# A change to a kernel

A Trainium2 kernel in raw Bass. Each change is traced through the code before it is run; then its result is given, and at the end why.

## The inputs

From the reference program:

~~~python
D_MODEL = 1024
BATCH = 1
SEQ = 512
DEPTH = 2
GRID_W = 64
CTX_LEN = 256
QBLK = 128
ROPE_THETA = 10000.0
EPS = 1e-6
POOL_GROUPS = 4
POOL_CH = 64
POOL_DIM = POOL_GROUPS * POOL_CH
POOL_WINDOWS = (2, 4, 8, 16)
HEAD_DIM = 64
GQA_HEADS = 12
GQA_KV_HEADS = 4
GQA_GROUP = GQA_HEADS // GQA_KV_HEADS
GQA_Q_DIM = GQA_HEADS * HEAD_DIM
GQA_KV_DIM = GQA_KV_HEADS * HEAD_DIM
L0_IN = POOL_DIM + GQA_Q_DIM + 2 * GQA_KV_DIM
L0_MIX = POOL_DIM + GQA_Q_DIM
MLA_HEADS = 8
MLA_NOPE = 64
MLA_ROPE = 32
MLA_QK = MLA_NOPE + MLA_ROPE
MLA_V = 64
MLA_Q_LORA = 384
MLA_KV_LORA = 256
NA_HEADS = 8
NA_HEAD_DIM = 64
NA_DIM = NA_HEADS * NA_HEAD_DIM
NA_ROWS = 8
NA_COLS = 16
L1_IN = MLA_Q_LORA + MLA_KV_LORA + MLA_ROPE + 3 * NA_DIM
L1_MIX = MLA_HEADS * MLA_V + NA_DIM
FFN_DIM = -(-8 * D_MODEL // (3 * 256)) * 256
DEPTH_2 = 1
N_HEADS = D_MODEL // HEAD_DIM
N_MOBA = N_HEADS // 4
N_FOX = (N_HEADS - N_MOBA) // 2
N_DIL = N_HEADS - N_MOBA - N_FOX
N_ALIBI = N_MOBA + N_DIL
def setup_inputs(seed=0):
    out = dict(first_inputs(seed))
    for name, value in second_inputs(seed + 1).items():
        if name != "x":
            out[name + "_2"] = value
    return out
def setup_inputs(seed=0):
    import zlib
    import numpy as np
    out = dict(_drawn_inputs(seed))
    spreads = {}
    factors = {'l0_norm_mix': 3.039,
     'l0_pool_scale': 3.076,
     'l0_q_gain': 8.0,
     'l0_k_gain': 8.0,
     'l1_norm_mix': 6.691,
     'l1_mla_q_a_gain': 8.0,
     'l1_mla_kv_a_gain': 4.081,
     'l1_mla_q_gain': 8.0,
     'l1_mla_k_gain': 8.0,
     'l1_na_q_gain': 8.0,
     'l1_na_k_gain': 8.0,
     'l1_na_rpb': 8.0,
     'attn_norm_2': 2.983,
     'q_gain_2': 6.324,
     'k_gain_2': 6.273,
     'out_gain_2': 37.494,
     'mlp_norm_2': 10.606}
    for name, (base, spread) in spreads.items():
        noise = np.random.default_rng([zlib.crc32(name.encode()), seed]).standard_normal(out[name].shape)
        drawn = base * np.exp(spread * noise) if base else spread * noise
        out[name] = jnp.asarray(drawn.astype(out[name].dtype))
    for name, factor in factors.items():
        out[name] = (out[name] * factor).astype(out[name].dtype)
    return out
~~~

## The kernel

This version passes the check below. Parts that the changes do not touch are left out, as marked.

~~~python
from contextlib import ExitStack
import numpy as np
import concourse.bass as bass
from concourse import mybir
ALU = mybir.AluOpType
ACT = mybir.ActivationFunctionType
F32 = mybir.dt.float32
F32R = mybir.dt.float32r
AX_X = mybir.AxisListType.X
P = 128
D = 1024
KD = D // P
# ... lines 13 to 32 left out
def shape_tables():
    p = np.arange(P)
    same64 = (p[:, None] // HD == p[None, :] // HD)
    mats = np.zeros((P, 7, P), np.float32)
# ... lines 37 to 62 left out
    for g, w in enumerate(POOL_W):
        for lo_t, n in ((0, TX), (TX, TC)):
            t = np.arange(n)
            cnt = np.clip(t - w // 2 + w, 0, n) - np.clip(t - w // 2, 0, n)
# ... lines 67 to 90 left out
def build(nc, A, out):
    with ExitStack() as ctx:
        def sb(name, shape, dt=F32):
            return ctx.enter_context(nc.sbuf_tensor(name, shape, dt))
        def sem(name):
            return ctx.enter_context(nc.semaphore(name))
# ... lines 97 to 111 left out
        mats = sb("mats", [P, 6, P])
# ... lines 113 to 117 left out
        cs = sb("cs", [P, KD, 32])
# ... lines 119 to 127 left out
        G = [ctx.enter_context(nc.psum_tensor(f"G{i}", [P, 1024], F32)) for i in range(4)]
# ... lines 129 to 133 left out
        af, bf = plain_a[:], plain_b[:]
        def part(base, at, *dims):
            n = int(np.prod(dims))
            v = base[:, at:at + n]
            if len(dims) == 1:
                return v
            return v.rearrange("p (a b) -> p a b", a=dims[0])
        ident, ones_d, blk64, ones_q, ones_kv, rot64 = (mats[:, i, :] for i in range(6))
        halves = vrow[:, 0, :]
        q0T, k0T = part(bf, 0, 6, T), part(bf, 6 * T, 2, T)
        PB = 8 * T
        UPW = 8 + TX + 8 + 8 + TC + 8
        upad, ptmp = part(bf, PB, 2, UPW), part(bf, PB + 2 * UPW, 2, UPW)
        dT = part(bf, PB + 4 * UPW, 2, T)
        nrm0, rsm0 = part(bf, PB + 2 * T, T), part(bf, PB + 3 * T, 6, P)
        v0 = part(vreg, 0, 6, GKV * HD)
        nqT, nkT = part(bf, 0, 4, TX), part(bf, 4 * TX, 4, T)
        nv = part(bf, 5120, 6, NAH * HD)
        ckvn, cqn = part(bf, 8192, 2, T), part(bf, 9728, 3, TX)
        mqT, mkT = part(af, 0, MH, TX), part(af, MH * TX, MH, T)
        o1 = part(af, 10240, 4, TX)
        mvx, mvc = part(bf, 10240, 4, 512), part(vreg, 0, 2, 512)
        tab_a, tab_b = part(af, 4096, 4, 768), part(af, 0, 4, 512)
        namask, rpb_rows = ssq[:], arow[:].rearrange("p a b -> p (a b)").rearrange("p (a b) -> p a b", a=4)
        ot12, nrm2 = rope, vreg[:, 1024:1024 + TX]
        craw = part(vreg, 0, 3, TX)
        krbuf = ssq
        invb, invt = ssq[:, 0:TX], stat[:, 2, 0:16]
        krr, krsq = part(ssq, 0, 6, MROPE), part(ssq, 192, 6, MROPE)
        krt = [part(ssq, 384 + 128 * i, 4, MROPE) for i in range(2)]
        krb, krs = ssq[:, 640:646], ssq[:, 648:654]
        tcos, tsin = (part(rope[:, 0, :], 128 * i, 4, MROPE) for i in range(2))
        rgain = [rope[:, 0, 256 + MROPE * i:256 + MROPE * i + MROPE] for i in range(2)]
        cosg = [part(rope[:, 1, :], 256 * i, 4, MROPE) for i in range(2)]
        sing = [part(rope[:, 1, :], 256 * i + 128, 4, MROPE) for i in range(2)]
        wkv1 = rt[:].rearrange("p a b -> p (a b)")
        kvraw = part(bf, 5120, 2, T)
        q2T, k2T, v2 = part(bf, 0, 8, TX), part(bf, 4096, 8, TX), part(bf, 8192, 4, D)
        ot3 = part(af, 0, 2, TX)
        foxtab = af[:, 1024:1024 + 7680].rearrange("p (a b c) -> p a b c", a=3, b=2)
        slopetab = [rt, part(af, 8704, 2, TX)]
        band0, sel = part(af, 9728, TX), part(af, 10240, N_FOX, P)
        diag3, ssg3 = part(af, 11008, TX), part(af, 11520, TX)
# ... lines 177 to 182 left out
        nrm3 = part(bf, 4096, KD, TX)
        fhi = big_b[:, 0:4096].rearrange("p (k t) -> p k t", k=KD)
        flo = big_b[:, 4096:8192].rearrange("p (k t) -> p k t", k=KD)
        gsig = part(vreg, 0, 3, TX)
# ... lines 187 to 193 stand in the diff
            def __init__(self, tiles):
                self.tiles = tiles
            def __getitem__(self, at):
                return self.tiles[at[1]][:, at[2]]
# ... lines 198 to 221 left out
        unit_done = sem("unit_done")
        aux_done = sem("aux_done")
        gfree = [sem(f"gfree{i}") for i in range(4)]
        plan = {}
        cnt = {"r": 0, "u": 0, "g": 0, "a": 0}
# ... lines 227 to 229 left out
        def use_ring(n_dmas=1):
            r = cnt["r"]
            cnt["r"] += 1
            before = ring_total[r - RING] if r >= RING else 0
            ring_total.append(before + 16 * n_dmas)
            return r
        def plan_unit(key, split=True, n_dmas=1, r=None):
# ... lines 237 to 239 left out
            if split:
                u = cnt["u"]
                cnt["u"] += 1
                unit_ring.append(r)
            plan[key] = (u, r, cnt["g"])
            cnt["g"] += 1
        def plan_aux(key, group=None):
            if group is None:
                group = cnt["g"]
                cnt["g"] += 1
            plan[key] = (cnt["a"], group)
            cnt["a"] += 1
            return group
        def plan_ada(l, i):
            for q in range(4):
                plan_unit(("ada", l, i, q), split=False)
                if q:
                    cnt["g"] -= 1
                    plan["ada", l, i, q] = plan["ada", l, i, q][:2] + (cnt["g"] - 1,)
# ... lines 259 to 262 left out
        for i in (1, 2):
            for q in range(4):
                plan["ada", 0, i, q] = (None, None, cnt["g"])
            cnt["g"] += 1
# ... lines 267 to 277 left out
        def plan_inputs(st, units, vts, sums, two=(), ada=(), deferred=None):
            seq = []
            open_group = None
            early = None
            for n in range(len(units) + 2):
                if n < len(units):
                    plan_unit((st, "U", n), True, 2 if n in two else 1, early)
                    early = None
                    seq.append(("U", n))
                if n == 1 and deferred is not None:
                    plan_aux(("spread", deferred), plan_aux(("norm", deferred)))
# ... lines 289 to 295 stand in the diff
                if n - 1 in vts:
                    plan_aux((st, "V", n - 1))
                    seq.append(("V", n - 1))
                if n - 1 in sums:
                    open_group = plan_aux((st, "S", n - 1), None if sums[n - 1]["start"] else open_group)
                    seq.append(("S", n - 1))
                if n - 2 in sums and sums[n - 2]["rope"]:
                    plan_aux((st, "R", n - 2))
                    seq.append(("R", n - 2))
            plan[st, "seq"] = seq
# ... lines 306 to 327 left out
        LAST_GAIN = (0, 3)
        ADA_IN0 = [LAST_GAIN, None] + [(0, 4 + i) for i in range(8)]
        ADA_WOUT0 = [(1, i) for i in range(7)]
        ADA_DOWN0 = [None] + [(1, 7 + i) for i in range(5)]
        plan_inputs("in0", L0_COLS, L0_V, S0, two=L0_Q, ada=ADA_IN0)
        plan_aux(("pool", 0))
        plan_aux(("pool", 1))
        def plan_square(key, ada=()):
            early = None
            n_dmas = 5 if key == ("wout", 0) else 1
            for m in range(KD):
                plan_unit(key + (m,), n_dmas=n_dmas, r=early)
                early = None
                if 0 < m <= len(ada) and ada[m - 1]:
                    plan_aux(("adaT",) + ada[m - 1])
                if m < len(ada) and ada[m]:
                    early = use_ring(n_dmas)
                    plan_ada(*ada[m])
# ... lines 346 to 460 left out
        class Pairs:
            def __init__(self, st, units, per, lag, banks, wide, spread):
# ... lines 463 to 469 left out
                for un in units:
# ... lines 471 to 474 left out
                    for g in range(len(groups)):
                        if g % 3 == 1:
                            n_dve += 1
                            self.by.append(("ptd", n_dve))
                        else:
                            n_act += 1
                            self.by.append(("pta", n_act))
                    self.act.append(n_act)
                    self.dve.append(n_dve)
                self.base.append(len(self.by))
# ... lines 485 to 489 left out
            def bank(self, key):
                b = self.use[key] % 2
                return G[3][:, 512 * b:512 * b + 512]
            def scores(self, n, h):
                b = 512 * (n % 2) if self.banks == 2 else 0
                return G[h][:, b:b + self.units[n]["w"]]
# ... lines 496 to 549 left out
            if 3 <= n < PA3.n + 3:
                PA3.take(("pv", n - 3))
        PH = {}
        def stage_sems(st, *names):
            for n in names:
# ... lines 555 to 561 stand in the diff
        stage_sems("norm5", "inv")
        stage_sems("latent", "hi", "lo")
        stage_sems("lat", "wkv", "cos", "gain", "table", "krsq", "step", "square", "ss", "std", "tok", "vcopy")
        stage_sems("att2", "rpb0", "rpb1", "mask", "table")
        stage_sems("fin", "x", "copy", "out")
# ... lines 567 to 587 left out
        stage_sems("att3", "slope", "foxtab", "cumrow", "foxrow", "rowfree", "square", "added", "gsum", "gcopy", "gstd",
# ... lines 589 to 593 left out
        def when(what, count):
            return PH[what], count + BASE.get(what, 0)
        def product_of(key, j=0):
            u, r, _ = plan[key]
            if r is None:
                return PH["set", "staged"], key[2]
# ... lines 600 to 609 left out
            eng.sem_inc(gfree[group_of(key) % 4], 1)
        def ps(key, n=T, rows=P):
            return G[group_of(key) % 4][0:rows, 0:n]
        block = ctx.enter_context(nc.Block())
        @block.sync
# ... lines 615 to 621 stand in the diff
                r = plan["ada", l, i, q][1]
                if r >= RING:
                    sp.wait_ge(raw_free[r % RING], r // RING)
                sp.dma_start(raw[:, r % RING].rearrange("p (a b) c -> p a (b c)", a=2),
                             w[:, 2 * q:2 * q + 2, 512 * i:512 * i + 512]).then_inc(landed[r % RING], 16)
            with nc.allow_non_contiguous_dma(reason="small vectors"):
                def rows_of(name, width=P):
                    return A[name].rearrange("(a p) -> a p", p=width)
                two = lambda name, w: A[name].rearrange("a (b p) -> (a b) p", p=w)
                sp.dma_start(ident, A["mats"][:, 0]).then_inc(PH["set", "cond"], 16)
                sp.wait_ge(*when(("set", "zero"), 1))
                for key, src in (("c", two("c", P)), ("c_ctx", rows_of("c_ctx"))):
                    sp.dma_start(vrow[VC[key]:VC[key] + KD, 1, :], src).then_inc(PH["set", "cond"], 16)
                for q in range(RING):
                    load_ada(0, 0, q)
                sp.dma_start(ones_d, A["mats"][:, 1]).then_inc(PH["set", "ones"], 16)
                for q in range(4):
                    load_staged(1, q)
                at = 0
                for name in ("l0_ada_b", "l0_norm_mix", "l0_norm_ffn", "l1_ada_b", "l1_norm_mix", "l1_norm_ffn"):
                    n = A[name].shape[0] // P
                    sp.dma_start(vrow[at:at + n, 0, :], rows_of(name)).then_inc(PH["set", "rows"], 16)
                    at += n
                for key, src in (("an2", two("attn_norm_2", P)),
# ... lines 646 to 648 left out
                                 ("q2", A["q_gain_2"].rearrange("a (b c) d -> (a b) (c d)", c=2)),
                                 ("k2", A["k_gain_2"].rearrange("a (b c) d -> (a b) (c d)", c=2))):
                    n = src.shape[0]
                    sp.dma_start(vrow[VC[key]:VC[key] + n, 1, :], src).then_inc(PH["set", "rows"], 16)
                for key, name in (("q0", "l0_q_gain"), ("k0", "l0_k_gain"), ("nq", "l1_na_q_gain"), ("nk", "l1_na_k_gain")):
                    for i in range(2):
                        sp.dma_start(vrow[VC[key]:VC[key] + 1, 1, HD * i:HD * i + HD],
                                     A[name].rearrange("(a p) -> a p", a=1)).then_inc(PH["set", "rows"], 16)
                for key, name in (("mq", "l1_mla_q_gain"), ("mk", "l1_mla_k_gain")):
                    sp.dma_start(vrow[VC[key]:VC[key] + 1, 1, 0:HD],
# ... lines 659 to 665 stand in the diff
                if r >= RING:
                    sp.wait_ge(raw_free[r % RING], r // RING + j)
                at = 0
                for src, width in blocks:
                    ins = sp.dma_start(raw[:, r % RING, 0:rows, at:at + width], src)
                    ins.then_inc(landed[r % RING], 16)
                    at += width
            def ada(l, i):
                for q in range(4):
                    load_ada(l, i, q)
# ... lines 676 to 684 stand in the diff
                def tile(m):
                    if key == ("wout", 0):
                        paired_rows(m)
                        return
                    load(plan[key + (m,)][1], [(w[:, :, P * m:P * m + P], P)], rows=rows)
                for m in range(KD):
                    if not (0 < m <= len(ada_groups) and ada_groups[m - 1]):
                        tile(m)
                    if m < len(ada_groups) and ada_groups[m]:
                        tile(m + 1)
                        ada(*ada_groups[m])
            def paired_rows(m):
                r = plan["wout", 0, m][1]
                cols = slice(P * m, P * m + P)
                heads = A["l0_w_out"][POOL_ROWS:, :].rearrange("(g h j p) n -> h p g j n", g=2, h=2, j=3)
                if r >= RING:
                    sp.wait_ge(raw_free[r % RING], r // RING)
                sp.dma_start(raw[:, r % RING, 0:2, :], columns("l0_w_out")[:, 0:2, cols]).then_inc(landed[r % RING], 16)
                for h in range(2):
                    for g in range(2):
                        sp.dma_start(raw[HD * h:HD * h + HD, r % RING, 2 + 3 * g:5 + 3 * g, :],
                                     heads[h][:, g, :, cols]).then_inc(landed[r % RING], 16)
            def relative_rows(t):
                with nc.allow_non_contiguous_dma(reason="small table"):
                    for head in (2 * t, 2 * t + 1):
                        for r in range(TX // GRID):
                            src = bass.AP(pad_dram.tensor, (head * 15 + 7 - r) * 47, [[1, 16], [47, 8], [1, 32]])
                            sp.dma_start(rpb_rows[16 * r:16 * r + 16, head % 4].rearrange("p (a b) -> p a b", a=8),
                                         src).then_inc(PH["att2", f"rpb{t % 2}"], 16)
            def square_matrix(name, l):
                w = columns(name) if len(A[name].shape) == 2 else A[name].rearrange("a (k p) n -> p (a k) n", p=P)
                r0 = plan["wout", l, 0][1]
                with sp.Fori(0, 2) as j:
                    for b in range(4):
                        load(r0 + b, [(w[:, :, bass.ds((j * 4 + b) * P, P)], P)], j)
            def ffn(l, ups, down, chunks):
                for c, (f0, nf) in enumerate(chunks):
                    r0 = plan["up", l, c, 0][1]
                    per = 4 // len(ups)
                    with sp.Fori(0, nf // per) as j:
# ... lines 725 to 731 left out
                    with sp.Fori(0, 2) as j:
# ... lines 733 to 738 left out
            sp.wait_ge(*when(("in0", "rotated"), 8))
            sp.dma_start(wkv1, wkv[:, 1, :]).then_inc(PH["lat", "wkv"], 16)
            inputs("in1", "l1_w_in", L1_COLS)
            for i, (w, width) in enumerate(((wq[:, 0], 768), (wq[:, 1], 768), (wq[:, 2], 768), (wkv[:, 0], 1024))):
                r = LATW[i]
                sp.wait_ge(raw_free[r % RING], r // RING)
                sp.dma_start(raw[:, r % RING].rearrange("p a b -> p (a b)")[:, 0:width],
# ... lines 746 to 748 left out
            for t in (2, 3):
                sp.wait_ge(*when(("att2", "table"), 2 * (t - 1)))
# ... lines 751 to 755 left out
            up2 = A["w_up_2"].rearrange("a (k p) n -> p (a k) n", p=P)
            down2 = A["w_down_2"].rearrange("a (k p) n -> p (a k) n", p=P)
            ffn(2, [up2], down2, FF2_CHUNKS)
            for t in range(4):
                sp.wait_ge(*when(("fin", "copy"), t + 1))
                sp.dma_start(out[0, P * t:P * t + P, :], ostage[:, t, :]).then_inc(PH["fin", "out"], 16)
            sp.wait_ge(*when(("fin", "out"), 64))
        @block.gpsimd
        def _(pool):
            pool.memset(vrow[:, 1, :], 0.0).then_inc(PH["set", "zero"], 1)
            pool.memset(cs[:], 0.0).then_inc(PH["set", "cszero"], 1)
# ... lines 767 to 769 left out
            with nc.allow_non_contiguous_dma(reason="small table"):
                pool.dma_start(zrow[0:NAH * 15, :], A["l1_na_rpb"].rearrange("h r c -> (h r) c")).then_inc(PH["set", "padrow"], 16)
            pool.wait_ge(*when(("set", "padrow"), 16))
            pool.tensor_copy(zpad[0:NAH * 15, 8:39], zrow[0:NAH * 15, ::-1]).then_inc(PH["set", "pad"], 1)
# ... lines 774 to 939 left out
        def _(act):
# ... lines 941 to 954 left out
            def ada(l, i):
                act.wait_ge(*product_of(("ada", l, i, 3)))
                turn = i + 12 * l
                if turn >= 2:
                    act.wait_ge(*auxiliary(("adaT", (turn - 2) // 12, (turn - 2) % 12)))
                key = ("ada", l, i, 3)
                release(act.activation(arow[:, turn % 2, :], G[group_of(key) % 4][:, 0:512], ACT.Copy), key)
# ... lines 962 to 1191 left out
            def ffn(l, chunks, ranges, last_i):
# ... lines 1193 to 1195 left out
                for c, (f0, nf) in enumerate(chunks):
# ... lines 1197 to 1200 left out
                    def gated_turn(j):
                        for b in range(4):
# ... lines 1203 to 1205 left out
                            if b % 2 == 0:
# ... lines 1207 to 1209 left out
                                act.activation(qr[:, b // 2, 0:n], G[g][:, 0:n], ACT.Silu).then_inc(PH[sems, "act"], 1)
# ... lines 1211 to 1246 left out
                    for m in range(KD):
# ... lines 1248 to 1251 left out
                        if l == 0 and last and m < len(ADA_DOWN0) and ADA_DOWN0[m]:
                            ada(*ADA_DOWN0[m])
# ... lines 1254 to 1258 left out
            act.dma_start(xtok[:, 0:4, :], A["x"].rearrange("a (t p) d -> p (a t) d", p=P)).then_inc(PH["set", "xload"], 16)
            act.dma_start(xtok[:, 4:6, :], A["ctx"].rearrange("a (t p) d -> p (a t) d", p=P)).then_inc(PH["set", "cload"], 16)
            act.wait_ge(*auxiliary("cond"))
            act.wait_ge(*when(("set", "cszero"), 1))
            act.activation(cs[:, :, 0], ps("cond")[:, 0:KD], ACT.Silu)
            act.activation(cs[:, :, 1], ps("cond")[:, KD:2 * KD], ACT.Silu).then_inc(PH["set", "silu"], 1)
# ... lines 1265 to 1270 left out
            for t in range(6):
                if t == 4:
                    act.wait_ge(*when(("set", "cload"), 16))
                ins = act.activation(bf[:, D * t:D * t + D], xtok[:, t, :], ACT.Square, accum_out=stat[:, 2, t:t + 1])
# ... lines 1275 to 1278 left out
            ada(0, 0)
            ada(0, 1)
# ... lines 1281 to 1285 left out
                act.sem_inc(PH["set", "xact"], 1)
            act.wait_ge(*auxiliary("vec"))
            act.dma_start(halves[0:12], A["mats"][0:12, 6]).then_inc(PH["set", "halves"], 16)
            ada(0, 2)
# ... lines 1290 to 1300 left out
            ada(*LAST_GAIN)
# ... lines 1302 to 1304 left out
            with nc.allow_non_contiguous_dma(reason="small vectors"):
                act.dma_start(rope[:], A["rope"][:, 0:2]).then_inc(PH["set", "tables"], 16)
                act.dma_start(dT, A["icnt"]).then_inc(PH["set", "icnt"], 16)
                act.dma_start(bfox[:], A["b_forget_2"].rearrange("a b -> b a")).then_inc(PH["set", "b"], 16)
                act.wait_ge(*when(("set", "poolz"), 1))
                for g in range(4):
                    o = HD * (g % 2)
                    act.dma_start(poolw[o:o + HD, g // 2, o:o + HD], A["l0_pool_w"][g]).then_inc(PH["set", "poolw"], 16)
            def pool_tile(i):
                def f(key):
                    g = ps(key)
                    act.activation(upad[:, i, 8:8 + TX], g[:, 0:TX], ACT.Copy)
                    ins = act.activation(upad[:, i, 24 + TX:24 + T], g[:, TX:T], ACT.Copy)
                    release(ins, key)
                return f
            inputs("in0", S0, L0_V, 12, {n: pool_tile(i) for i, n in enumerate(L0_POOL)}, ada_groups=ADA_IN0)
            for i in range(2):
                key = ("pool", i)
# ... lines 1323 to 1329 left out
            act.dma_start(rope[:, 0, 0:256], A["tokrope"]).then_inc(PH["lat", "cos"], 16)
            for i, name in enumerate(("l1_mla_q_gain", "l1_mla_k_gain")):
                act.dma_start(rgain[i], bass.AP(A[name].tensor, HD, [[0, P], [1, MROPE]])).then_inc(PH["lat", "gain"], 16)
# ... lines 1333 to 1341 left out
            act.dma_start(namask, A["namask"].rearrange("p a b -> p (a b)")).then_inc(PH["att2", "mask"], 16)
# ... lines 1343 to 1347 left out
            act.dma_start(band12[:], A["band"][:, 1:3, 0:TX]).then_inc(PH["set", "band"], 16)
# ... lines 1349 to 1367 left out
            act.dma_start(band0, A["band"][:, 0, 0:TX]).then_inc(PH["set", "tri"], 16)
            act.dma_start(sel[0:N_FOX], A["sel"]).then_inc(PH["set", "tri"], 16)
            act.dma_start(tri, A["band"][:, 3, 3 * P:4 * P]).then_inc(PH["set", "tri"], 16)
# ... lines 1371 to 1374 left out
        def _(pe):
            def take_group(g):
                if g >= 4:
                    pe.wait_ge(gfree[g % 4], g // 4)
            def unit(key, rhi, rlo, ranges, k_tiles=KD, j=0, h_ready=None, between={}):
# ... lines 1380 to 1383 left out
                for k in range(k_tiles):
                    if h_ready is not None:
                        pe.wait_ge(*when(h_ready[:2], k + 1 + (h_ready[2] if len(h_ready) > 2 else 0)))
                    for t0, w in ranges:
                        o = G[g % 4][:, t0:t0 + w]
# ... lines 1389 to 1395 left out
            def first_units(keys, ranges_of, h_ready, rhs=(hhi, hlo), order=range(KD), after=0, between={}):
                for key in keys:
                    _, r, g = plan[key]
                    pe.wait_ge(raw_free[r % RING], r // RING + 1)
                    take_group(g)
                steps = [(at, i) for at in range(KD - 2) for i in range(len(keys))]
                steps += [(at, i) for i in range(len(keys)) for at in range(KD - 2, KD)]
                for at, i in steps:
# ... lines 1404 to 1406 left out
                    for t0, w in ranges_of(i):
                        o = G[g % 4][:, t0:t0 + w]
# ... lines 1409 to 1415 left out
            def ada(l, i):
                g = plan["ada", l, i, 0][2]
                take_group(g)
                for q in range(4):
                    r = plan["ada", l, i, q][1]
                    pe.wait_ge(landed[r % RING], ring_total[r])
                    w = raw[:, r % RING].rearrange("p (a b) c -> p a (b c)", a=2)
                    for k in range(2):
                        cg = 2 * (q % 2) + k
# ... lines 1425 to 1430 stand in the diff
                key = ("ada", l, i, 3)
                pe.wait_ge(gfree[group_of(key) % 4], group_of(key) // 4 + 1)
                pe.wait_ge(*when(("set", "adasel"), 1))
                take_group(g)
                for b in range(4):
                    mm = pe.matmul(G[g % 4][:, 2 * b:2 * b + 2], arow[:, turn % 2, P * b:P * b + P], adasel[:],
                                   start=True, stop=True)
                aux(mm)
            def latent_rows():
# ... lines 1440 to 1443 left out
                for n in range(LAT + 2):
                    if n < LAT:
                        a, g = plan["lat", "rows", n]
                        take_group(g)
# ... lines 1448 to 1451 left out
                        for k, w in enumerate(weights):
                            for t0 in range(0, width, 512):
                                t1 = min(t0 + 512, width)
                                mm = pe.matmul(G[g % 4][:, t0:t1], x[:, k], w[:, t0:t1], start=k == 0,
                                               stop=k == len(weights) - 1)
                        aux(mm)
                    if n >= 2:
                        a, g = plan["lat", "turn", n - 2]
                        take_group(g)
                        pe.wait_ge(*when(("lat", "tok"), n - 1))
                        for h in range(MH):
                            mm = pe.transpose(G[g % 4][0:MQK, P * h:P * h + P], tokens_of(n - 2)[:, h], ident)
                        aux(mm)
            def latent_key_rows():
                a, g = plan["lat", "kr"]
                take_group(g)
                pe.wait_ge(*when(("in1", "kr"), 1))
                for t in range(6):
                    mm = pe.transpose(G[g % 4][:, MROPE * t:MROPE * t + MROPE], krbuf[HD:MQK, P * t:P * t + P],
# ... lines 1471 to 1474 left out
            def norm(i, n):
                a, g = plan["norm", i]
                pe.wait_ge(*when((f"res{i}", "ssq"), KD))
                take_group(g)
                for t in range(n // P):
                    mm = pe.matmul(G[g % 4][:, t:t + 1], ssq[:, P * t:P * t + P], ones_d[:, 0:1], start=True, stop=True)
                aux(mm)
                a, g = plan["spread", i]
                take_group(g)
                pe.wait_ge(*when((f"norm{i}", "diag"), 1))
                for t0 in range(0, n, 512):
                    w = min(512, n - t0)
                    mm = pe.matmul(G[g % 4][:, t0:t0 + w], ones_d, rsb[:, 0, t0:t0 + w], start=True, stop=True)
                aux(mm)
            def mean_squares(i):
                a, g = plan["norm", i]
                pe.wait_ge(*when((f"res{i}", "ssq"), KD))
                take_group(g)
                for t in range(4):
                    mm = pe.matmul(G[g % 4][:, t:t + 1], ssq[:, P * t:P * t + P], ones_d[:, 0:1], start=True, stop=True)
                aux(mm)
            def spread_roots(i):
                a, g = plan["spread", i]
                pe.wait_ge(*when((f"norm{i}", "diag"), 1))
                aux(pe.matmul(G[g % 4][:, 0:TX], ones_d, rsb[:, 0, 0:TX], start=True, stop=True))
            def late_norm(i):
                return {2: lambda: mean_squares(i), KD - 1: lambda: spread_roots(i)}
            def inputs(st, sums, vts, rhs, n_units, ranges_of, h_ready=None, deferred=None):
                vs = sorted(vts)
                for op, n in plan[st, "seq"]:
                    if op in ("A", "AT"):
                        if n != LAST_GAIN:
                            (ada if op == "A" else ada_turn)(*n)
                        continue
                    if op == "U":
                        if deferred is not None and n < 2:
# ... lines 1511 to 1518 stand in the diff
                    a, g = plan[st, op, n]
                    if op == "V":
                        i = vs.index(n)
                        pe.wait_ge(*when((st, "vcopy"), i + 1))
                        take_group(g)
                        tiles = 4 if st == "in2" else 6
                        for t in range(tiles):
                            mm = pe.transpose(G[g % 4][:, P * t:P * t + P], tmp[:, i % 2, P * t:P * t + P], ident)
                    elif op == "S":
                        it = sums[n]
                        pe.wait_ge(*when((st, "square"), it["s"] + 1))
                        if it["start"]:
                            take_group(g)
                        for t0 in range(0, it["n"], 512):
                            w = min(512, it["n"] - t0)
                            mm = pe.matmul(G[g % 4][:, t0:t0 + w], it["mat"], sq[:, it["s"] % 2, t0:t0 + w],
                                           start=it["start"], stop=it["stop"])
                    else:
                        it = sums[n]
                        pe.wait_ge(*when((st, "normed"), normed_before(sums, it["s"] + 1)))
                        take_group(g)
                        mm = pe.matmul(G[g % 4][:, 0:TX], rot64, it["dst"][:, 0:TX], start=True, stop=True)
# ... lines 1541 to 1561 left out
            def pair_turn(C, n, g):
# ... lines 1563 to 1569 left out
                for i, (h, j) in enumerate(C.groups[n][g]):
                    at = 512 * (u % 2) + P * i
                    mm = pe.transpose(G[2][:, at:at + P], C.probs(n, h)[:, P * j:P * j + P], ident)
# ... lines 1573 to 1659 left out
            def square(key, rhs, ranges, k_tiles=KD, ada_groups=(), first_ready=None):
                for m in range(KD):
                    unit(key + (m,), rhs[0], rhs[1], ranges, k_tiles=k_tiles, h_ready=first_ready if m == 0 else None)
                    if 0 < m <= len(ada_groups) and ada_groups[m - 1]:
                        ada_turn(*ada_groups[m - 1])
                    if m < len(ada_groups) and ada_groups[m]:
                        ada(*ada_groups[m])
            def wout(l, rhs, ranges):
                square(("wout", l), rhs, ranges, ada_groups=ADA_WOUT0 if l == 0 else ())
            def ffn(l, chunks, ranges, h_ready):
                per = 4 if l == 2 else 2
                tiles = 0
                for c, (f0, nf) in enumerate(chunks):
# ... lines 1673 to 1678 left out
                    elif c == 0:
# ... lines 1680 to 1696 left out
            aux(pe.transpose(G[g % 4][:, 0:2 * KD], vrow[0:2 * KD, 1, :], ident[0:2 * KD, 0:2 * KD]))
            pe.wait_ge(*when(("set", "silu"), 1))
            def turn_tokens(m):
                a, g = plan["xin", m]
                take_group(g)
# ... lines 1702 to 1717 stand in the diff
            for m in range(4):
                turn_tokens(m)
            ada_staged(1)
            for m in range(4, KD):
# ... lines 1722 to 1725 left out
            take_group(g)
            for t0, w in X_CTX:
                mm = pe.matmul(G[g % 4][:, t0:t0 + w], ones_d, rsb[:, 0, t0:t0 + w], start=True, stop=True)
# ... lines 1729 to 1731 left out
            take_group(g)
            pe.transpose(G[g % 4][:, 0:P], vrow[:, 0, :], ident)
            aux(pe.transpose(G[g % 4][:, P:P + VROWS2], vrow[0:VROWS2, 1, :], ident[0:VROWS2, 0:VROWS2]))
            ada_turn(0, 0)
            ada_staged(2)
            ada_turn(0, 1)
            ada_turn(0, 2)
# ... lines 1739 to 1741 left out
            for i in range(2):
                a, g = plan["pool", i]
                take_group(g)
                for t0, w in X_CTX:
                    mm = pe.matmul(G[g % 4][:, t0:t0 + w], poolw[:, i, :], dT[:, i, t0:t0 + w], start=True, stop=True)
# ... lines 1747 to 1789 left out
            for t in range(4):
                a, g = plan["xout", t]
                take_group(g)
# ... lines 1793 to 1796 left out
        def _(dve):
            dve_step = PH["set", "steps"]
            chain = [0]
            def mark(ins):
                chain[0] += 1
                return ins.then_inc(dve_step, 1)
# ... lines 1803 to 1941 left out
            def pair_copies(C, n):
                if 0 <= n < C.n and len(C.groups[n]) > 1:
# ... lines 1944 to 1948 left out
                    dve.tensor_copy(C.turned(n)[:, 512:512 + w],
                                    G[2][:, 512 * (u % 2):512 * (u % 2) + w]).then_inc(PH[C.st, "ptd"], 1)
# ... lines 1951 to 2146 left out
            def residual_tiles(keys, i, ranges, gate, ada_groups=()):
                n = sum(r[1] for r in ranges)
                for m in range(KD + 1):
                    if m < KD:
# ... lines 2151 to 2155 left out
                        if 0 < m <= len(ada_groups) and ada_groups[m - 1]:
                            ada_columns(*ada_groups[m - 1])
# ... lines 2158 to 2170 left out
            def ffn(l, chunks, ranges, gate, last_i):
# ... lines 2172 to 2174 left out
                for c, (f0, nf) in enumerate(chunks):
# ... lines 2176 to 2181 left out
                    def gated_turn(j):
                        for b in range(2):
# ... lines 2184 to 2189 left out
                            dve.tensor_tensor(sq[:, b, 0:n], G[gu][:, 0:n], qr[:, b, 0:n], ALU.mult).then_inc(PH[sems, "prod"], 1)
# ... lines 2191 to 2197 left out
                    def plain_turn(j):
                        for b in range(4):
# ... lines 2200 to 2202 left out
                            dve.scalar_tensor_tensor(out=qr[:, b % 2, 0:n], in0=G[g][:, 0:n], scalar=0.0, in1=invb,
# ... lines 2204 to 2225 left out
            mark(dve.memset(eps[:], EPS))
            dve.wait_ge(*when(("set", "cond"), 48))
            dve.tensor_reduce(adasel[:], ident.rearrange("p (a b) -> p b a", b=32)[:, 0:2, :], AX_X,
                              ALU.add).then_inc(PH["set", "adasel"], 1)
            dve.wait_ge(*when(("set", "cond"), 48))
# ... lines 2231 to 2237 stand in the diff
                dve.tensor_copy(xT[:, m, :], ps(key)).then_inc(PH["res0", "x"], 1)
                dve.wait_ge(*when(("res0", "x"), m + 1))
                free(dve, key)
            dve.wait_ge(*when(("norm0", "std"), 1))
# ... lines 2242 to 2252 left out
                dve.tensor_tensor(xn[:, m, :], xT[:, m, :], ps(key), ALU.mult).then_inc(PH["set", "xnorm"], 1)
# ... lines 2254 to 2257 left out
            dve.tensor_copy(vcol[:, 1, 0:VROWS2], ps("vec")[:, P:P + VROWS2]).then_inc(PH["set", "cols"], 1)
            dve.wait_ge(*when(("set", "cols"), 1))
# ... lines 2260 to 2279 left out
                    dve.wait_ge(*when(("norm0", "hi"), k + 1))
                    dve.tensor_tensor(hlo[:, k, :], tmp[:, k % 2, :], hhi[:, k, :].bitcast(F32),
                                      ALU.subtract).then_inc(PH["norm0", "h"], 1)
            first_gain(2)
# ... lines 2284 to 2289 stand in the diff
            for c0, w, d in scaled:
                ins = mark(dve.tensor_scalar(vcol[:, 1, c0:c0 + w], vcol[:, 1, c0:c0 + w], float(d) ** -0.5, None, ALU.mult))
            dve.wait_ge(dve_step, chain[0])
            dve.sem_inc(PH["set", "cols"], 1)
# ... lines 2294 to 2340 left out
            def scaled_unit(n):
# ... lines 2342 to 2345 left out
                elif n == 24:
# ... lines 2347 to 2361 left out
            for t in range(4):
                dve.wait_ge(*auxiliary(("xout", t)))
                dve.tensor_copy(ostage[:, t, :], G[group_of(("xout", t)) % 4][:]).then_inc(PH["fin", "copy"], 1)
# ... lines 2365 to 2390 left out
~~~

## The check

Each version is built for the chip and then run in the instruction-level simulator with its race detector on. The run must end, and the outputs must be finite and agree with the reference within bounds. A version can fail by a data race, a semaphore race, a deadlock, NaN or inf, wrong values, a read of memory that it has not written, or a refusal by the build. The simulator fills memory that was never written with NaN and refuses most reads of bytes that still belong to an earlier tile. The race detector takes semaphore waits and drains, with what follows from them, as order. Queue order serves between TensorE's matmuls and transposes, except in the row-tile case below; on another engine it does not order a compute instruction's write after an earlier compute instruction's read, whatever the distance. It also counts as data races, when nothing orders them, two engines on one PSUM bank and 32-partition quadrant, reads included; two matmuls from different row tiles of one tiling mode into one bank and quadrant; and two Pool instructions in which different Q7 cores both read or both write the same 16 partitions, the cores being counted from each operand's start partition. A wait on an engine's compute instruction covers its earlier compute instructions. Most reads of SBUF or PSUM bytes last written under another tensor's name are refused, padding included.

## Change 1, to the kernel above

~~~diff
--- before.py
+++ after.py
@@ -187,7 +187,10 @@
         cum = rope[:, 0, :]
         lsig = rope[:, 1, :]
         xtok, xn = part(af, 0, 6, D), part(bf, 0, KD, T)
-        staged = {1: part(af, 6144, KD, 512), 2: part(bf, 8192, KD, 512)}
+        def staged(i, q):
+            if i == 3:
+                return part(bf if q < 2 else af, (6144 if q < 2 else 10240) + 1024 * (q % 2), 2, 512)
+            return part(af, 6144 + 1024 * q, 2, 512) if i == 1 else part(bf, 8192 + 1024 * q, 2, 512)
         ostage = part(af, 0, 4, D)
         zpad, zrow = part(bf, 0, 47), part(bf, 128, 31)
         class Tiles:
@@ -289,7 +292,12 @@
                 if 0 < n <= len(ada) and ada[n - 1]:
                     plan_aux(("adaT",) + ada[n - 1])
                     seq.append(("AT", ada[n - 1]))
-                if n < len(ada) and ada[n]:
+                if n < len(ada) and ada[n] == LAST_GAIN:
+                    for q in range(4):
+                        plan[("ada",) + LAST_GAIN + (q,)] = (None, None, cnt["g"])
+                    cnt["g"] += 1
+                    seq.append(("A", LAST_GAIN))
+                elif n < len(ada) and ada[n]:
                     early = use_ring(2 if n + 1 in two else 1)
                     plan_ada(*ada[n])
                     seq.append(("A", ada[n]))
@@ -555,7 +563,7 @@
                 PH[st, n] = sem(f"{st}_{n}")
         stage_sems("set", "xact", "gain", "rest", "xnorm", "cload", "ones", "staged", "cond", "tables", "zero", "rows", "cols", "xload", "padrow", "pad", "poolw", "poolz",
                    "silu", "b", "icnt", "band", "steps", "mats", "cszero", "adasel", "halves", "tri")
-        stage_sems("staged", *[f"{i}{q}" for i in (1, 2) for q in range(4)])
+        stage_sems("staged", *[f"{i}{q}" for i in (1, 2, 3) for q in range(4)])
         stage_sems("in0", "pooling", "pooled", "pooly", "pooldone")
         stage_sems("in1", "kr")
         stage_sems("in2", "fg", "cum", "evac", "gate")
@@ -615,7 +623,7 @@
         def _(sp):
             def load_staged(i, q):
                 w = A["l0_ada_w"].rearrange("(k p) n -> p k n", p=P)
-                sp.dma_start(staged[i][:, 2 * q:2 * q + 2, :],
+                sp.dma_start(staged(i, q),
                              w[:, 2 * q:2 * q + 2, 512 * i:512 * i + 512]).then_inc(PH["staged", f"{i}{q}"], 16)
             def load_ada(l, i, q):
                 w = A[f"l{l}_ada_w"].rearrange("(k p) n -> p k n", p=P)
@@ -659,7 +667,6 @@
                                  A[name].rearrange("(a p) -> a p", a=1)[:, 0:HD]).then_inc(PH["set", "rows"], 16)
                 for q in range(4):
                     load_staged(2, q)
-                sp.dma_start(mats[:, 2:6], A["mats"][:, 2:6]).then_inc(PH["set", "mats"], 16)
             def columns(name):
                 return A[name].rearrange("(k p) n -> p k n", p=P)
             def load(r, blocks, j=0, rows=KD):
@@ -676,9 +683,13 @@
             def inputs(st, name, cols, ada_groups=()):
                 w = columns(name) if len(A[name].shape) == 2 else A[name].rearrange("a (k p) n -> p (a k) n", p=P)
                 for n in range(len(cols)):
-                    if n == 0 or n > len(ada_groups) or not ada_groups[n - 1]:
+                    if n == 0 or n > len(ada_groups) or ada_groups[n - 1] in (None, LAST_GAIN):
                         load(plan[st, "U", n][1], [(w[:, :, c:c + m], m) for c, m in cols[n]])
-                    if n < len(ada_groups) and ada_groups[n]:
+                    if st == "in0" and n == 1:
+                        for q in range(4):
+                            load_staged(3, q)
+                        sp.dma_start(mats[:, 2:6], A["mats"][:, 2:6]).then_inc(PH["set", "mats"], 16)
+                    if n < len(ada_groups) and ada_groups[n] not in (None, LAST_GAIN):
                         load(plan[st, "U", n + 1][1], [(w[:, :, c:c + m], m) for c, m in cols[n + 1]])
                         ada(*ada_groups[n])
             def square_with_ada(key, w, rows, ada_groups):
@@ -1425,6 +1436,16 @@
                         mm = pe.matmul(G[g % 4][32 * cg:32 * cg + 32, 0:512], cs[:, 2 * q + k, :], w[:, k],
                                        start=q < 2, stop=q >= 2)
                     mm.then_inc(raw_free[r % RING], 1)
+            def ada_staged(i):
+                g = plan["ada", 0, i, 0][2]
+                take_group(g)
+                for q in range(4):
+                    pe.wait_ge(PH["staged", f"{i}{q}"], 16)
+                    for k in range(2):
+                        cg = 2 * (q % 2) + k
+                        mm = pe.matmul(G[g % 4][32 * cg:32 * cg + 32, 0:512], cs[:, 2 * q + k, :], staged(i, q)[:, k],
+                                       start=q < 2, stop=q >= 2)
+                mm.then_inc(PH["set", "staged"], 1)
             def ada_turn(l, i):
                 a, g = plan["adaT", l, i]
                 turn = i + 12 * l
@@ -1511,8 +1532,10 @@
                             unit((st, "U", n), rhs[0], rhs[1], ranges_of(n), h_ready=h_ready if n == 0 else None,
                                  between=late_norm(deferred) if n else {})
                         elif n == 0:
-                            late = {1: lambda: ada(*LAST_GAIN), 2: lambda: ada_turn(*LAST_GAIN)} if st == "in0" else {}
+                            late = {1: lambda: ada_staged(3), 2: lambda: ada_turn(*LAST_GAIN)} if st == "in0" else {}
                             first_units([(st, "U", 0), (st, "U", 1)], ranges_of, h_ready, between=late)
+                            if st == "in0":
+                                pe.wait_ge(*when(("set", "mats"), 16))
                         elif n > 1:
                             unit((st, "U", n), rhs[0], rhs[1], ranges_of(n))
                         continue
@@ -1702,16 +1725,6 @@
                 for t in range(6):
                     mm = pe.transpose(G[g % 4][:, P * t:P * t + P], xtok[:, t, P * m:P * m + P], ident)
                 aux(mm)
-            def ada_staged(i):
-                g = plan["ada", 0, i, 0][2]
-                take_group(g)
-                for q in range(4):
-                    pe.wait_ge(PH["staged", f"{i}{q}"], 16)
-                    for k in range(2):
-                        cg = 2 * (q % 2) + k
-                        mm = pe.matmul(G[g % 4][32 * cg:32 * cg + 32, 0:512], cs[:, 2 * q + k, :], staged[i][:, 2 * q + k],
-                                       start=q < 2, stop=q >= 2)
-                mm.then_inc(PH["set", "staged"], 1)
             ada(0, 0)
             pe.wait_ge(*when(("set", "xload"), 16))
             pe.wait_ge(*when(("set", "cload"), 16))
@@ -2231,7 +2244,6 @@
             mark(dve.tensor_reduce(qmask[:], ident[0:12, 0:12].rearrange("p (a b) -> p a b", b=2), AX_X, ALU.add))
             mark(dve.memset(zero8[:], 0.0))
             mark(dve.memset(stat[:], 0.0))
-            mark(dve.memset(upad[:], 0.0))
             for m in range(4):
                 key = ("xin", m)
                 dve.wait_ge(*auxiliary(key))
@@ -2284,6 +2296,8 @@
             first_norm(0)
             first_gain(3)
             first_norm(4)
+            dve.wait_ge(PH["set", "staged"], 3)
+            mark(dve.memset(upad[:], 0.0))
             mark(dve.memset(vcol[HD:MQK, 1, VC["mq"]:VC["mk"] + 1], 1.0))
             dve.wait_ge(dve_step, chain[0])
             scaled = ((VC["q2"], 8, HD), (VC["q0"], 1, HD), (VC["nq"], 1, HD), (VC["mq"], 1, MQK))
~~~

### Trace

1. The diff in order.
   - `staged` becomes a function. i=1 and i=2 keep their bytes. i=3 takes `bf` 6144 and 7168 for q=0,1, and `af` 10240 and 11264 for q=2,3, each of shape [P,2,512].
   - `plan_inputs`: LAST_GAIN (0,3) gets `(None, None, g)` and no ring slots.
   - Semaphores `staged_30` to `staged_33` are added.
   - `load_staged` writes `staged(i, q)`.
   - The `mats[:, 2:6]` DMA leaves the setup. SP `inputs` issues it, and the four staged loads, at in0 n=1.
   - PE `ada_staged` moves, `late[1]` calls `ada_staged(3)`, and a wait on `mats` follows `first_units`.
   - DVE: the `upad` memset moves behind a wait on `staged` ≥ 3.

2. Bytes of the new slots. `PB` = 8·768 = 6144 and `UPW` = 800. So `upad` is bf 6144..7744, `ptmp` 7744..9344, and `dT` 9344..10880. The new slots are bf 6144..8192 and af 10240..12288. `xn` is bf 0..6144, and the ACT Square scratch is `bf[:, D*t:D*t+D]`, t=0..5, also ending at 6144. `zpad` and `zrow` lie below 159. `staged(2)` starts at 8192. In af, `xtok` ends at 6144 and `staged(1)` at 10240. `o1 = part(af, 10240, 4, TX)` reaches 12288, so the tensor is long enough. The slots touch only `upad`, `ptmp` and `nrm0` among the setup and in0 views printed.

3. Does the unguarded DMA into those slots race with an earlier access? The only printed setup write there was the DVE memset of `upad`, and that is removed. `ptmp` and `nrm0` (7680..8448) belong to pooling and the norms after it. No earlier reader or writer is printed, so this closes.

4. Who reads the slots? PE does `pe.wait_ge(PH["staged", f"{i}{q}"], 16)` before each q. Each of these semaphores receives one DMA of 16, so 16 means all data has landed, as the Trainium skill's DMA page requires ("Why a DMA increments its semaphore by 16"). The shape `w[:, 2q:2q+2, 1536:2048]` is [P,2,512], which matches. The `[:, k]` index replaces `[:, 2*q + k]` correctly: for i=1, q=3, k=1 the old tile 7 is at 6144+3584, and the new one is at 6144+3072+512, the same.

5. Accumulation. cg = 2·(q%2)+k: q=0 starts quadrants 0,1, q=1 starts 2,3, q=2 adds to 0,1 and q=3 adds to 2,3. One start per quadrant clears only its own bits, since the Trainium skill's PSUM page puts the zero region at bank × written quadrants. This closes.

6. Groups. With g for U0, the old plan gave U0=g, ada=g+1 (four `plan_unit` calls, three taken back), U1=g+2, adaT=g+3. The new branch stores `cnt["g"]` after U0 and adds 1, giving the same numbers. `take_group` and `gfree` stay in step.

7. Ring. `for q in range(RING): load_ada(0, 0, q)` loads exactly the four quarters of the group, so RING = 4. Old: ada(0,0) r=0..3, U0=4, U1=5, LAST_GAIN 6..9, U2=10. New: U0=4, U1=5, U2=6, U3=7 (early), ada(0,4)=8..11. The shift is 4, so every later slot keeps its residue. Loads wait `r // RING` increments: U2 waits `raw_free[2]` ≥ 1 from ada(0,0) q=2. The planned and awaited counts both come from `plan`.

8. SP loop by hand.
   - n=0: U0 is loaded, and `ada_groups[0]` is LAST_GAIN, so no ada.
   - n=1: `ada_groups[0] in (None, LAST_GAIN)` loads U1, then staged 3 and mats.
   - n=2: `ada_groups[1]` is None, so U2, then U3 and ada(0,4).
   - n=3: skipped, since U3 is in. A middle trip, n=6, behaves like n=3 for its own tile, then loads U7 and ada.
   - n=10: `ada_groups[9]` is (0,11), so its tile came at n=9; the list has length 10, so no ada follows. n=11: 11 > 10, plain load.

   Each unit is loaded once, in ring order.

9. Can the late loads deadlock? They follow U0 and U1, which wait `raw_free[0]` and `raw_free[1]` ≥ 1, both incremented in PE `ada(0, 0)`. PE runs that before tokens and staged groups. Nothing in those waits needs mats or staged 3. `ada_staged(3)` therefore gets its data. An unseen PE wait on `mats` after `ada(0, 0)` would be met too.

10. Is mats read before its new wait? `seq` starts U0, A, U1, AT, then S at n=1. `blk64` and the other square matrices serve S, and `rot64` serves R. Both come after the `first_units` call at U0. Setup products use `ident` and `ones_d`; `late[2]` uses `adasel`. The wait `pe.wait_ge(*when(("set", "mats"), 16))` precedes the first S and closes this.

11. ACT `ada(*LAST_GAIN)`: `product_of` sees r None and returns `staged`, key[2] = 3. PE increments once per staged group in the order 1, 2, 3, and the increment sits on the last matmul. MATMULs complete in program order, so 3 means that all eight products are in. `release` keeps the gfree count that `ada_turn` waits on.

12. DVE: the wait on `staged` ≥ 3 comes after `first_norm(4)`. Gain 3 needs the same product, so no new cycle arises. The memset of 6144..7744 then follows PE's reads of q=0 and q=1, so both the overwrite and the older DMA write are ordered.

13. Is ACT's write `upad[:, i, 8:8 + TX]` ordered after the moved memset? The memset is marked, then `dve.wait_ge(dve_step, chain[0])` and `dve.sem_inc(PH["set", "cols"], 1)` publish it as cols = 2. No printed ACT wait takes it up, and the place of `L0_POOL` among the twelve units is left out. If the pool units came first with no such wait, the h tiles (made before the memset) would not cover it. If they come later, DVE's frees and norms would. The printed lines do not decide this; it remains the open risk.

14. ACT's `dT` DMA writes 9344..10880, over staged 2. ACT has by then passed staged ≥ 3 in `ada(*LAST_GAIN)`, so PE's reads are done. `ptmp` overlaps staged 3 q=1 in 7744..8192; pooling needs filled `upad` first, which comes from U products that follow `ada_staged(3)` on PE. Closed.

15. Step counts. Taking one `mark` away early lowers `chain[0]`, a Python count that DVE waits read afresh. ACT's `accum_out=stat[:, 2, ...]` needs the `stat` memset, and its wait is left out. The removed mark came after `stat`, so a wait counted to `stat` still holds. Only a literal that included `upad` would be disturbed, and none is printed. Four more semaphores against the 256 on the core, of which some are reserved, cannot be totalled here.

16. Weighing. Addresses, ring residues, PSUM groups, load order and the mats wait all close. The riskiest new access is the late `upad` memset beside ACT's pool-tile writes. The reads before it close on `dve.wait_ge(PH["set", "staged"], 3)`; the writes after it could be ordered through `cols`, but no ACT wait on it is printed. Nothing printed shows a failure, so a pass is forecast, with a data race on `upad` as the next possibility.

Verdict before the run: it passes the check (chance of passing: 73 in 100).

### Result

The version failed with a data race.

~~~text
RaceCondition: Single-core race (core 0)
WRITE(plain_b_50) without proper synchronization with prior op WRITE(plain_b_50) which is DVE instruction #52, but this WRITE is only synchronized with DVE instructions through #51.
Prior Instruction I-16614 : DVE Memset wait:S[set_staged]>=3 out=[dt.float32@plain_b_50_set+6144:[[12288, 128], [1, 1600]]] mode=Const constant=0  update:S[set_steps]++1
Current Instruction I-1961 : ACT Activation wait:S[unit_done]>=3 out=[dt.float32@plain_b_50_set+6152:[[12288, 128], [1, 512]]] in=[dt.float32@G2_set:[[1024, 128], [1, 512]], 0, 1, 0] func=ActivationFunctionType.Copy 
~~~

## Trying a fix

Step 13 left this open: ACT #I-1961 writes `upad` at 6152 after `unit_done` >= 3, covering DVE through #51; memset #52, just after `first_norm(4)`, is outside. The repair must put the memset before the last h tile, so that existing waits cover it, without guessing a `cols` count.

~~~diff
--- before.py
+++ after.py
@@ -2296,7 +2296,7 @@
             first_norm(0)
             first_gain(3)
-            first_norm(4)
             dve.wait_ge(PH["set", "staged"], 3)
             mark(dve.memset(upad[:], 0.0))
+            first_norm(4)
             mark(dve.memset(vcol[HD:MQK, 1, VC["mq"]:VC["mk"] + 1], 1.0))
             dve.wait_ge(dve_step, chain[0])
~~~

The memset now precedes the DVE instruction #51 that the ACT write already covers through PE, while its `staged` >= 3 wait still orders PE's reads before it. `ada_staged(3)` needs only early h tiles, and gain 3 already depends on it, so a deadlock is unlikely. `chain[0]` is recounted. A second race hidden behind this one remains the main risk. Chance of passing: 86 in 100.

The patched version passed the check.

The pass shows that the existing waits cover the memset once it stands before `first_norm(4)`, whose h increments reach ACT through the projection products. This cures the fault, though the patched version was not run on a chip. The last four h tiles now stand behind the `staged` wait and the memset. That `first_gain(3)` already waits for staged group 3 rests on left-out lines. Another remedy is an ACT wait for the `cols` increment after the memset, ahead of ACT's in0 `inputs` call.

## Why change 1 failed

Outside TensorE's own matmuls and transposes, semaphore waits and drains, with what follows from them, are the order; this rule comes from the check. Before the change the memset stood ahead of the `xin` copies, so every later DVE increment that reached ACT covered it. The Trainium skill's architecture overview calls unsynced access by independent engines a real hazard. A late memset could zero projected values on a chip, though the work of the third unit makes that order unlikely (not run).

The trace in hindsight. Step 13 found the exact pair and asked the right question, but closed on "The printed lines do not decide this", and step 16 turned the open question into a forecast of a pass.

The printed code leaned the other way. `pool_tile` is printed whole and has no wait before its two writes, and the diff touches no ACT line. Moving the memset to the end of the chain of h tiles removes its cover. Either a new wait on the way to the consumer has to replace that cover, or the memset has to stand before the last h tile, as in the patched version.

Step 13 also allowed that "DVE's frees and norms" would cover later pool units. The message places the race at the third unit, before any such cover reached ACT. Step 12 checked only the accesses before the memset; the pass bears out the order that its `staged` wait gives them.

To carry over. When an initialising write is moved later on its engine, find the increment after its new place that each later writer or reader on another engine waits for, directly or through a third engine; earlier increments that used to cover it no longer do.
